# A change to a kernel

A Trainium2 kernel in Tile. Each change is traced through the code before it is run; then its result is given, and at the end why.

## The inputs

From the reference program:

~~~python
D_MODEL = 2048
BATCH = 1
SEQ = 512
DEPTH = 1
N_META = 16
CONV_K = 4
GDN_HEADS = 8
GDN_DK = 128
GDN_DV = 128
GDN_CHUNK = 64
GLA_HEADS = 4
GLA_DK = 128
GLA_DV = 256
GLA_CHUNK = 16
GLA_GATE_RANK = 16
GLA_GATE_NORMALIZER = 16.0
GDN_QK = GDN_HEADS * GDN_DK
GDN_V = GDN_HEADS * GDN_DV
GLA_QK = GLA_HEADS * GLA_DK
GLA_V = GLA_HEADS * GLA_DV
MIX_WIDTH = GDN_V + GLA_V
D_FF = -(-8 * D_MODEL // (3 * 256)) * 256
IN_SPLITS = (2 * GDN_QK + GDN_V, GDN_V, GDN_HEADS, GDN_HEADS, GLA_QK, GLA_QK, GLA_V, GLA_V, GLA_GATE_RANK)
D_IN = sum(IN_SPLITS)
IN_OFFSETS = tuple(int(i) for i in np.cumsum(IN_SPLITS)[:-1])
NORM_EPS = 1e-6
kernel_name = "hybrid_gdn_gla_meta_block"
_first_inputs = setup_inputs
_narrow_inputs = setup_inputs
~~~

The reference program's inputs, by name, type and shape:

~~~text
x: float32 [1, 512, 2048]
meta_tokens: float32 [16, 2048]
attn_norm_w: float32 [1, 2048]
w_in: float32 [1, 2048, 7200]
gdn_conv_w: float32 [1, 4, 3072]
gdn_a_log: float32 [1, 8]
gdn_dt_bias: float32 [1, 8]
gdn_norm_w: float32 [1, 128]
gla_gate_w2: float32 [1, 16, 512]
gla_gate_b: float32 [1, 512]
gla_norm_w: float32 [1, 256]
w_out: float32 [1, 2048, 2048]
ffn_norm_w: float32 [1, 2048]
w_gate: float32 [1, 2048, 5632]
w_up: float32 [1, 2048, 5632]
w_down: float32 [1, 5632, 2048]
final_norm_w: float32 [2048]
~~~

## The kernel

This version passes the check below. Parts that the changes do not touch are left out, as marked.

~~~python
import math
from contextlib import ExitStack
import concourse.bass as bass
import concourse.tile as tile
from concourse import mybir
from concourse.masks import make_identity
from concourse._compat import with_exitstack
F32 = mybir.dt.float32
F32R = mybir.dt.float32r
I32 = mybir.dt.int32
AF = mybir.ActivationFunctionType
ALU = mybir.AluOpType
AX = mybir.AxisListType.X
PSUM = bass.MemoryType.PSUM
DRAM = bass.MemoryType.DRAM
P = 128
D = 2048
KT = D // P
NM = 16
T = 512
NT = T // P
L = NM + T
HL = L // 2
DFF = 5632
EPS = 1e-6
GH, DK = 8, 128
LH = 4
O_Q, O_K, O_V, O_Z, O_A = 0, 1024, 2048, 3072, 4096
O_LQ, O_LK, O_LV, O_LR, O_LO = 4112, 4624, 5136, 6160, 7184
NCH = 5
AR = 21
TB = 11
RAW = 2
WB = 3
DMA_NS = (500, 3500)
SEM_NS = 140
WARM = 9
ORDER = "q0 k0 a0 v0 q1 k1 v1 q2 k2 v2 q3 k3 v3 Q0 V0 V1 Q1 V2 V3 z0 z1 z2 z3 R0 R1 R2 R3"
ZC = 1
EAGER = 1
LATE = 3
SPARE = 2
LIM = 6500
SP_CONV = 2
SP_GLA = 2
SQ = 1
SG = 1
INV = 2
PTB = 8
UB = 3
N2S = 22
KBLK = (12, 12, 10, 6, 4)
CS = [NM] + [P] * 4
CO = [0] + [NM + P * i for i in range(4)]
# ... lines 55 to 57 left out
    dma = 0.0
    chain = 0.0
class Paced:
    def __init__(self, eng, clock, fixed, rate):
        self.eng, self.clock, self.fixed, self.rate = eng, clock, fixed, rate
        self.end = 0.0
# ... lines 64 to 86 left out
):
    nc = tc.nc
    clock = Clock()
    V, A, G, PE, SP = (Paced(*a) for a in (
# ... lines 91 to 93 left out
    LN_EXP = "natural_log_exp_and_others"
    def pool(stack, name, **kw):
        return stack.enter_context(tc.tile_pool(name=name, bufs=kw.pop("bufs", 1), **kw))
    const = pool(ctx, "const")
    wp = pool(ctx, "wp")
# ... lines 99 to 106 left out
    def pd(name):
        return psD.tile([P, 512], F32, name=name, tag="d")
    def pm(name):
        return psM.tile([P, 512], F32, name=name, tag="m")
    live, promised = [0], [0]
    def ta(name, w=L):
        live[0] += 1
        return ar.tile([P, 536], F32, name=name, tag="a")[:, 0:w]
    def tb(name, dt=F32):
        return mx.tile([P, 2, P], dt, name=name, tag="b", bufs=TB)
    def two(ap):
        return ap.rearrange("p (h c) -> p h c", h=2)
    def flat(ap):
        return ap.rearrange("p a b -> p (a b)")
    tasks = []
    lim = [LIM]
    def tick():
        for t in list(tasks):
            if max(V.end, A.end) > clock.now + lim[0]:
                break
            if t[1] <= clock.now:
                step(t)
        clock.chain = clock.now
    def step(t):
        clock.chain = clock.now
        clock.dma = 0.0
        t[1] = math.inf
        try:
            t[1] = (next(t[0]) or 0) + max(clock.chain, clock.dma)
        except StopIteration:
            tasks.remove(t)
    def spawn(gen):
        tasks.append([gen, 0])
    def drain():
        while tasks:
            clock.now += 500
            tick()
    def need(ok):
        stop = clock.now + 1e6
        while not ok():
            assert clock.now < stop
            clock.now += 200
            tick()
    hooks = []
    flags = set()
    def until(f):
        while f not in flags:
            yield
    def free(n):
        live[0] -= n
    def room(n, spare):
        while live[0] + n > AR - spare:
            yield
    def room_now(n):
        promised[0] -= n
        need(lambda: live[0] + n <= AR)
    held = {}
    def acquire(tag, n=1):
        while held.get(tag, 0) >= n:
            yield
        held[tag] = held.get(tag, 0) + 1
    def release(tag):
        held[tag] -= 1
    granules = []
    state = {"dma": 0, "split": 0}
    def grow(i):
        while len(granules) <= i and jobs:
            next_job()
    def fetch(i, eng=A):
        grow(i)
        while state["dma"] <= min(i, len(granules) - 1):
            g = granules[state["dma"]]
            pl, tag, n = g.get("place", (None, "raw", RAW))
            g["raw"] = (pl or wp).tile([P, g["kk"], g["cols"]], F32, name="raw", tag=tag, bufs=n)
            for ap, c in g["loads"]:
                eng.dma_start(out=g["raw"][:, :, c:c + ap.shape[-1]], in_=ap)
            state["dma"] += 1
    def split(i):
        grow(i)
        while state["split"] <= min(i, len(granules) - 1):
            fetch(state["split"])
            g = granules[state["split"]]
            state["split"] += 1
            raw = g.pop("raw")
            if "split" in g:
                g["w"] = g["split"](raw)
                continue
            last_split()
            h = wp.tile([P, g["kk"], g["cols"]], F32R, name="wh", tag="wh", bufs=WB)
            l = wp.tile([P, g["kk"], g["cols"]], F32R, name="wl", tag="wl", bufs=WB)
            A.copy(out=h, in_=raw)
            V.tensor_tensor(out=l, in0=raw, in1=h.bitcast(F32), op=ALU.subtract)
            g["w"] = (h, l)
    def run_granules(a, b):
        for i in range(a, b):
            g = granules[i]
            split(i + WB - 2)
            fetch(i + WB + RAW - 2)
            for n, u in enumerate(g["units"]):
                u(*g["w"])
                clock.chain = clock.now
                if n == (5 if hooks else 0):
                    split(i + WB - 1)
                if hooks:
                    hooks.pop(0)()
                else:
                    tick()
            split(i + WB - 1)
            g.pop("w", None)
            if g["after"]:
                g["after"]()
    A.preload_act_table_set(LN_EXP)
    ident = const.tile([P, P], F32, name="ident")
    make_identity(nc, ident)
    onesR = const.tile([P, P], F32R, name="onesR")
    ones = onesR.bitcast(F32)
    one_c = const.tile([P, 1], F32, name="one_c")
    V.memset(one_c, 1.0)
    V.tensor_copy(out=onesR, in_=one_c.to_broadcast([P, P]))
    eps_c = const.tile([P, 1], F32, name="eps_c")
    V.memset(eps_c, EPS)
    eps_q = const.tile([P, 1], F32, name="eps_q")
    V.memset(eps_q, EPS * DK)
    colA = const.tile([P, P], F32, name="colA")
    colB = const.tile([P, 8], F32, name="colB")
    rowsA, rowsB = flat(tb("rowsA"))[:, 0:P], tb("rowsB")
    rowsB = flat(rowsB)[:, 0:P]
    mt = [mx.tile([P, 4, 2, P], F32, name="nt", tag="nt", bufs=2).rearrange("p a b c -> p (a b c)") for _ in range(2)]
    A.dma_start(out=rowsA[96:112], in_=attn_w.rearrange("o (r c) -> (o r) c", c=P))
    A.dma_start(out=rowsA[112:128], in_=ffn_w.rearrange("o (r c) -> (o r) c", c=P))
    A.dma_start(out=rowsA[0:96], in_=conv_w.rearrange("o i (t c) -> (o i t) c", c=P))
    for g in range(2):
        A.dma_start(out=mt[g][0:NM], in_=meta[:, 1024 * g:1024 * g + 1024])
    aw = colA[:, 96:112]
    fw = colA[:, 112:128]
    gdnw = colB[:, 0:1]
    tri = mx.tile([P, P], F32, name="tri")
    suR = mx.tile([P, P], F32R, name="suR")
    su = suR.bitcast(F32)
    hi64 = mx.tile([P, 1], F32, name="hi64")
    rowm = mx.tile([P, NCH], F32, name="rowm")
    bd32 = mx.tile([P, P], F32, name="bd32")
    lm = {s: mx.tile([P, 64], F32, name=f"lm{s}") for s in (1, 2, 4, 8, 16, 32, 64)}
    alog_b = mx.tile([P, GH], F32, name="alog_b")
    dtb_b = mx.tile([P, GH], F32, name="dtb_b")
    z64 = mx.tile([P, 2, P], F32, name="z64")
    z128 = mx.tile([P, 2, P], F32, name="z128")
    idd = dram.tile([33, 32], F32, name="idd", tag="idd", bufs=1)
    ntms = [mx.tile([32, 2, 32], F32, name=f"ntm{i}") for i in range(2)]
    def t_consts():
        G.affine_select(out=tri, in_=ones, pattern=[[1, P]], compare_op=ALU.is_ge, fill=0.0, base=0,
                        channel_multiplier=-1)
        G.tensor_tensor(out=suR, in0=ones, in1=tri, op=ALU.subtract)
        V.memset(hi64, 0.0)
        V.memset(hi64[64:128], 1.0)
# ... lines 262 to 267 left out
        def blocks(dst, step, w):
            n, m = dst.shape[1:]
            G.affine_select(out=dst, in_=ones[:, 0:n * m].rearrange("p (n m) -> p n m", m=m),
                            pattern=[[-step, n], [0, m]], compare_op=ALU.is_ge, fill=0.0, base=0, channel_multiplier=1)
            G.affine_select(out=dst, in_=dst, pattern=[[step, n], [0, m]], compare_op=ALU.is_ge, fill=0.0,
                            base=w - 1, channel_multiplier=-1)
        blocks(bd32.rearrange("p (n m) -> p n m", m=32), 32, 32)
        yield
        for s in (1, 2, 4, 8, 16, 32, 64):
            blocks(lm[s].rearrange("p (n s) -> p n s", s=s), 2 * s, s)
            yield
        V.memset(rowsB, 0.0)
        SP.dma_start(out=rowsB[0:1], in_=gdn_w)
        SP.dma_start(out=rowsB[1:3], in_=gla_w.rearrange("o (r c) -> (o r) c", c=P))
        SP.dma_start(out=rowsB[3:7], in_=gate_b.rearrange("o (r c) -> (o r) c", c=P))
        SP.dma_start(out=alog_b, in_=a_log[0].partition_broadcast(P))
        SP.dma_start(out=dtb_b, in_=dt_bias[0].partition_broadcast(P))
        SP.dma_start(out=idd[0:32, :], in_=ident[0:32, 0:32])
        SP.dma_start(out=idd[32:33, :], in_=ident[64:65, 0:32])
        yield
        cps = pm("cps")
        PE.transpose(out=cps[:, 0:P], in_=rowsB, identity=ident)
        V.tensor_copy(out=colB, in_=cps[:, 0:8])
        flags.add("consts")
    def rstd_of(dst, ssq, n):
        A.activation(out=dst, in_=ssq, func=AF.Ln, bias=eps_c[0:ssq.shape[0]], scale=1.0 / n)
        A.activation(out=dst, in_=dst, func=AF.Exp, scale=-0.5)
    def row_bcast(*jobs):
        for _, cols, dg in jobs:
            n, t = cols.shape
            V.tensor_tensor(out=dg[0:n, 0:t * n].rearrange("p (t n) -> p t n", n=n),
                            in0=ident[0:n, None, 0:n].to_broadcast([n, t, n]),
                            in1=cols.unsqueeze(2).to_broadcast([n, t, n]), op=ALU.mult)
        yield
        for dst, cols, dg in jobs:
            n, t = cols.shape
            ps = pm("rb")
            mm(out=ps[:, 0:t * n], lhsT=ones[0:n, :], rhs=dg[0:n, 0:t * n], start=True, stop=True)
            V.tensor_copy(out=dst, in_=ps[:, 0:t * n])
    nA = [npA.tile([P, 8, L], F32R, name=f"nA{i}") for i in range(2)]
    nB = [npB.tile([P, 8, L], F32R, name=f"nB{i}") for i in range(2)]
    def nk(k):
        return [(nA if k < 8 else nB)[i][:, k % 8, :] for i in range(2)]
    R1 = const.tile([P, L], F32, name="R1")
    xv = x.rearrange("b (t p) d -> p (b t) d", p=P)
    ssq = const.tile([P, NT, 4], F32, name="ssq")
    ssm4 = const.tile([NM, 4], F32, name="ssm4")
    ssm = const.tile([NM, 1], F32, name="ssm")
    rs4 = const.tile([P, NT], F32, name="rs4")
    xq = [[ta(f"x{g}_{t}", 512) for t in range(NT)] for g in range(4)]
    def load_x(g):
        for t in range(NT):
            SP.dma_start(out=xq[g][t], in_=xv[:, t, 512 * g:512 * g + 512])
    def n_meta():
        mps = pm("mps")
        for k in range(KT):
            PE.transpose(out=mps[:, NM * k:NM * k + NM], in_=mt[k // 8][0:NM, P * (k % 8):P * (k % 8) + P],
                         identity=ident[0:NM, 0:NM])
        mtmp = flat(tb("mtmp")).rearrange("p (k c) -> p k c", c=NM)
        V.tensor_tensor(out=mtmp, in0=mps[:, 0:256].rearrange("p (k c) -> p k c", c=NM),
                        in1=aw.unsqueeze(2).to_broadcast([P, KT, NM]), op=ALU.mult)
        for i, n in enumerate((nA, nB)):
            A.copy(out=n[0][:, :, 0:NM], in_=mtmp[:, 8 * i:8 * i + 8, :])
            V.tensor_tensor(out=n[1][:, :, 0:NM], in0=mtmp[:, 8 * i:8 * i + 8, :],
                            in1=n[0][:, :, 0:NM].bitcast(F32), op=ALU.subtract)
    n_done = [0]
    def n_tile(k):
        ps = pm("xT")
        for t in range(NT):
            PE.transpose(out=ps[:, P * t:P * t + P], in_=xq[k // 4][t][:, P * (k % 4):P * (k % 4) + P],
                         identity=ident)
        h, l = nk(k)
        A.activation(out=h[:, NM:L], in_=ps, func=AF.Copy, scale=aw[:, k:k + 1])
        V.scalar_tensor_tensor(out=l[:, NM:L], in0=ps, scalar=aw[:, k:k + 1], in1=h[:, NM:L].bitcast(F32),
                               op0=ALU.mult, op1=ALU.subtract)
        n_done[0] = k + 1
    def junk():
        return mx.tile([P, L], F32, name="sg1", tag="sg1", bufs=SG)[:, 0:512]
    def x_sq(g, t):
        A.activation(out=junk(), in_=xq[g][t], func=AF.Square, accum_out=ssq[:, t, g:g + 1])
    def m_sq(g):
        A.activation(out=junk()[0:NM], in_=mt[g // 2][0:NM, 512 * (g % 2):512 * (g % 2) + 512], func=AF.Square,
                     accum_out=ssm4[:, g:g + 1])
    def t_norm():
        V.tensor_reduce(out=rs4, in_=ssq, axis=AX, op=ALU.add)
        V.tensor_reduce(out=ssm, in_=ssm4, axis=AX, op=ALU.add)
        rstd_of(rs4, rs4, D)
        rstd_of(ssm, ssm, D)
        yield
        yield from row_bcast((R1[:, 0:NM], ssm, mx.tile([P, L], F32, name="dg", tag="sg1", bufs=SG)),
                             (R1[:, NM:L], rs4, mx.tile([P, L], F32, name="dg", tag="sq", bufs=SQ)))
        flags.add("R1")
    w_in_v = w_in[0].rearrange("(k p) c -> p k c", p=P)
    def job(loads, evac, full=True, cols=256, mw=P, kk=4, after=None, mid=None, begin=None, hv=None):
        nct = max(1, cols // P)
        hv = hv or ([(0, HL), (HL, L)] if full else [(NM, L)])
        bank = {}
        def unit(ct, k, i):
            def f(wh, wl):
                if k == 0:
                    if ct == 0 and begin:
                        begin()
                    bank[ct] = [pd("dn") for _ in hv]
                w_h, w_l = (w[:, i, mw * ct:mw * ct + mw] for w in (wh, wl))
                need(lambda: k < n_done[0])
                n_h, n_l = nk(k)
                for lhs, mov, pi in ((w_h, n_h, 0), (w_h, n_l, 1), (w_l, n_h, 2)):
                    for hi, (a, b) in enumerate(hv):
                        mm(out=bank[ct][hi][0:mw, 0:b - a], lhsT=lhs, rhs=mov[:, a:b],
                           start=(k == 0 and pi == 0), stop=(k == KT - 1 and pi == 2))
                if k == KT - 1:
                    need(lambda: "R1" in flags)
                    for hi, (a, b) in enumerate(hv):
                        evac(ct, bank[ct][hi][0:mw, 0:b - a], a, b)
            return f
        for g in range(KT // kk):
            granules.append(dict(
                loads=[(w_in_v[:, kk * g:kk * g + kk, c0:c0 + w], c) for c0, w, c in loads], kk=kk, cols=cols,
                units=[unit(ct, kk * g + i, i) for ct in range(nct) for i in range(kk)],
                after=after if g == KT // kk - 1 else mid if g == KT // kk // 2 - 1 else None))
    def r1_evac(dst):
        def ev(ct, ps, a, b):
            V.tensor_tensor(out=dst[ct][:, a:b], in0=ps, in1=R1[0:ps.shape[0], a:b], op=ALU.mult)
        return ev
    tokc = mx.tile([P, NCH, 32], F32, name="tokc")
    gT = mx.tile([P, NCH, GH], F32, name="gT")
    gTH = mx.tile([P, NCH, GH], F32R, name="gTH")
    gTL = mx.tile([P, NCH, GH], F32R, name="gTL")
    bT = mx.tile([P, NCH, GH], F32, name="bT")
    t1 = mx.tile([P, NCH, GH], F32, name="t1")
    t2 = mx.tile([P, NCH, GH], F32, name="t2")
    nea = mx.tile([P, GH], F32, name="nea")
    exg = mx.tile([P, 3, NCH, GH], F32, name="exg")
    neg_egc = mx.tile([P, NCH, GH], F32, name="neg_egc")
    abT = mx.tile([64, L], F32, name="abT")
    def ab_job():
        hv = [(0, HL), (HL, L)]
        bank = []
        def split_ab(raw):
            w = wp.tile([P, 8, 64], F32R, name="wab", tag="wh", bufs=WB)
            A.copy(out=w[:, :, 0:32], in_=raw)
            V.tensor_tensor(out=w[:, :, 32:64], in0=raw, in1=w[:, :, 0:32].bitcast(F32), op=ALU.subtract)
            return (w,)
        def unit(k):
            def f(w):
                if k == 0:
                    bank.extend(pd("dn") for _ in hv)
                n_h, n_l = nk(k)
                for rows, mov, first in ((32, n_l, False), (64, n_h, False)) if k else ((64, n_h, True), (32, n_l, False)):
                    for ps, (a, b) in zip(bank, hv):
                        mm(out=ps[0:rows, 0:HL], lhsT=w[:, k % 8, 0:rows], rhs=mov[:, a:b], start=first,
                           stop=(k == KT - 1 and rows == 64))
                if k == KT - 1:
                    for ps, (a, b) in zip(bank, hv):
                        V.tensor_tensor(out=abT[:, a:b], in0=ps[0:64, 0:HL], in1=R1[0:64, a:b], op=ALU.mult)
                    spawn(t_ab())
            return f
        for g in range(2):
            granules.append(dict(
                loads=[(w_in_v[:, 8 * g:8 * g + 8, c0:c0 + 16], c) for c0, c in ((O_LO, 0), (O_A, 16))],
                kk=8, cols=32, split=split_ab, units=[unit(8 * g + i) for i in range(8)], after=None))
    def t_ab():
        yield from until("consts")
        V.memset(tokc, 0.0)
        ps = pm("abt")
# ... lines 433 to 436 left out
        V.tensor_copy(out=tokc[0:NM, 0, :], in_=halves[0:NM, 0, 0:32])
        V.tensor_copy(out=tokc[:, 1:NCH, :], in_=halves[:, 1:NCH, 0:32])
        V.tensor_tensor(out=tokc[0:NM, 0, :], in0=tokc[0:NM, 0, :], in1=halves[0:NM, 0, 32:64], op=ALU.add)
        V.tensor_tensor(out=tokc[:, 1:NCH, :], in0=tokc[:, 1:NCH, :], in1=halves[:, 1:NCH, 32:64], op=ALU.add)
        bc = lambda ap: ap[:, None, :].to_broadcast([P, NCH, GH])
        V.tensor_tensor(out=t1, in0=tokc[:, :, 16:24], in1=bc(dtb_b), op=ALU.add)
        yield
        A.activation(out=t2, in_=t1, func=AF.Abs)
        A.activation(out=t2, in_=t2, func=AF.Exp, scale=-1.0)
        A.activation(out=t2, in_=t2, func=AF.Ln, bias=one_c)
        A.activation(out=nea, in_=alog_b, func=AF.Exp)
        A.activation(out=bT, in_=tokc[:, :, 24:32], func=AF.Exp, scale=-1.0)
        yield
        V.scalar_tensor_tensor(out=t1, in0=t1, scalar=0.0, in1=t2, op0=ALU.max, op1=ALU.add)
        V.scalar_tensor_tensor(out=t1, in0=t1, scalar=-1.0, in1=bc(nea), op0=ALU.mult, op1=ALU.mult)
        V.tensor_tensor(out=gT, in0=t1, in1=rowm.unsqueeze(2).to_broadcast([P, NCH, GH]), op=ALU.mult)
        V.tensor_scalar(out=bT, in0=bT, scalar1=1.0, scalar2=None, op0=ALU.add)
        V.reciprocal(out=bT, in_=bT)
        V.tensor_copy(out=gTH, in_=gT)
        V.tensor_tensor(out=gTL, in0=gT, in1=gTH.bitcast(F32), op=ALU.subtract)
        yield
        ps = pm("gc")
        for i, m in enumerate((tri, su, ones)):
            mm(out=ps[:, 40 * i:40 * i + 40], lhsT=m, rhs=flat(gT), start=True, stop=True)
        A.activation(out=exg.rearrange("p i c h -> p (i c h)"), in_=ps[:, 0:120], func=AF.Exp)
        V.tensor_scalar(out=neg_egc, in0=exg[:, 0], scalar1=-1.0, scalar2=None, op0=ALU.mult)
        flags.add("ab")
    OM = [None] * 16
    mixd = dram.tile([KT, P, T], F32, name="mixd", tag="mixd", bufs=1)
    def t_silu(t, w):
        yield from acquire("sg1", SG)
        sg = mx.tile([P, L], F32, name="sg1", tag="sg1", bufs=SG)[:, 0:w]
        A.activation(out=sg, in_=t, func=AF.Abs)
        yield
        A.activation(out=sg, in_=sg, func=AF.Exp, scale=-1.0)
        A.activation(out=sg, in_=sg, func=AF.Ln, bias=one_c)
        yield
        V.scalar_tensor_tensor(out=sg, in0=t, scalar=0.0, in1=sg, op0=ALU.min, op1=ALU.subtract)
        yield
        A.activation(out=sg, in_=sg, func=AF.Exp)
        yield
        V.tensor_tensor(out=t, in0=t, in1=sg, op=ALU.mult)
        release("sg1")
    def squares(t, w):
        sH = mx.tile([P, L], F32R, name="sqH", tag="sqH", bufs=SQ)[:, 0:w]
        sL = mx.tile([P, L], F32R, name="sqL", tag="sqL", bufs=SQ)[:, 0:w]
        sq = mx.tile([P, L], F32, name="sq", tag="sq", bufs=SQ)[:, 0:w]
        A.activation(out=sq, in_=t, func=AF.Square)
        A.copy(out=sH, in_=sq)
        yield
        V.tensor_tensor(out=sL, in0=sq, in1=sH.bitcast(F32), op=ALU.subtract)
        return sq, (sH, sL)
    pres = {}
    def gdn_job(j, gi):
        def begin():
            room_now(2)
            pres[j, gi] = [ta("pre", L + 3) for _ in range(2)]
            for p_ in pres[j, gi]:
                G.memset(p_[:, 0:3], 0.0)
        def ev(ct, ps, a, b):
            V.tensor_tensor(out=pres[j, gi][ct][:, 3 + a:3 + b], in0=ps, in1=R1[:, a:b], op=ALU.mult)
        hv = ((NM - 4, 270), (270, L)) if gi == 0 else None
        job([((O_Q, O_K, O_V)[gi] + 256 * j, 256, 0)], ev, begin=begin, hv=hv,
            after=lambda: flags.add(("pre", j, gi)))
    def t_conv(j, gi, h, res):
        t = 8 * gi + 2 * j + h
        yield from until(("pre", j, gi))
        pre = pres[j, gi][h]
        yield from room(1, SP_CONV)
        o = NM if gi == 0 else 0
        w = L - o
        res[h] = ta("acc")
        acc = res[h][:, o:L]
        A.activation(out=acc, in_=pre[:, o:L], func=AF.Copy, scale=colA[:, t:t + 1])
        yield
        for i in range(1, 4):
            V.scalar_tensor_tensor(out=acc, in0=pre[:, o + i:L + i], scalar=colA[:, 24 * i + t:24 * i + t + 1],
                                   in1=acc, op0=ALU.mult, op1=ALU.add)
            yield
        free(1)
        yield from t_silu(acc, w)
        if gi < 2:
            yield from acquire("sq", SQ)
            rs, pair = yield from squares(acc, w)
            yield
            hv = ((0, w),) if gi == 0 else ((0, HL), (HL, L))
            ps = [pm("l2")[:, 0:b - a] for a, b in hv]
            for i, t_ in enumerate(pair):
                for p_, (a, b) in zip(ps, hv):
                    mm(out=p_, lhsT=onesR, rhs=t_[:, a:b], start=(i == 0), stop=(i == 1))
            for p_, (a, b) in zip(ps, hv):
                if gi == 0:
                    A.activation(out=rs[:, a:b], in_=p_, func=AF.Ln, bias=eps_q, scale=float(DK))
                else:
                    A.activation(out=rs[:, a:b], in_=p_, func=AF.Ln, bias=eps_c)
            yield
            A.activation(out=rs, in_=rs, func=AF.Exp, scale=-0.5)
            yield
            V.tensor_tensor(out=acc, in0=acc, in1=rs, op=ALU.mult)
            release("sq")
        flags.add(("conv", j, gi, h))
    def blk(ap, odd):
        return ap.rearrange("p h (a b c) -> p h a b c", a=2, b=2)[:, :, :, odd, :]
    def t_pair(j):
# ... lines 541 to 545 left out
        for gi in range(2):
            for h in range(2):
                yield from until(("conv", j, gi, h))
        flags.add(("qk", j))
        yield from until("ab")
        dn = dram.tile([34, 32, 32], F32, name="dn", tag="dn")
        dy = dram.tile([34, 33, 32], F32, name="dy", tag="dy")
        yield from acquire("nt", 2)
        nt = mx.tile([P, 4, 2, P], F32, name="nt", tag="nt", bufs=2)
        ntm = ntms[j % 2]
        PTs = []
        def decays(c):
            n = CS[c]
            g2 = []
            for gx in (gTH, gTL):
                t = tb("g2", F32R)
                G.tensor_tensor(out=t[0:n, :, 0:n], in0=tri[0:n, None, 0:n].to_broadcast([n, 2, n]),
                                in1=gx[0:n, c, hs:hs + 2].bitcast(F32).unsqueeze(2).to_broadcast([n, 2, n]),
                                op=ALU.mult)
                g2.append(t)
            return g2
        g2 = decays(0)
        yield
        for c in range(NCH):
# ... lines 570 to 601 left out
            if c > 0:
                pt = mx.tile([P, 2, P], F32, name="pt", tag="pt", bufs=PTB)
# ... lines 604 to 616 left out
        bl = mx.tile([102, 32, 32], F32, name="bl", tag="bl")
        y = mx.tile([102, 11, 32], F32, name="y", tag="y")
        tmp = mx.tile([102, 128], F32, name="tmp", tag="tmp")
# ... lines 620 to 640 left out
        yc = mx.tile([P, 8, 32], F32, name="yc", tag="yc")
        xc = mx.tile([P, 8, 32], F32, name="xc", tag="xc")
        ym = mx.tile([32, 2, 32], F32, name="ym", tag="ym")
        for b in range(4):
            SP.dma_start(out=yc[32 * b:32 * b + 32], in_=dy[8 * b:8 * b + 8, 0:32].rearrange("x s c -> s x c"))
        SP.dma_start(out=ym, in_=dy[32:34, 0:32].rearrange("x s c -> s x c"))
        yield
        V.transpose(out=flat(xc), in_=flat(yc))
        bdv = bd32.rearrange("p (a b) -> p a b", b=32)
        S = mx.tile([P, 2, P], F32, name="S", tag="S")
        ready = {}
        def prepare(c):
            n, o = CS[c], CO[c]
            if c > 0:
                i = c - 1
                yx = mx.tile([P, 2, 320], F32, name="yx", tag="yx", bufs=2)
# ... lines 657 to 736 left out
        def t_prepare():
            for h in range(2):
                yield from until(("conv", j, 2, h))
            for c in range(NCH):
                if c > 1:
                    yield from until(("scanned", j, c - 2))
                yield from prepare(c)
                yield
                if c == NCH - 1:
                    free(2)
                flags.add(("prepared", j, c))
# ... lines 748 to 781 left out
    def gate_job(base, j, **kw):
        def begin():
            room_now(2)
            zss[base, j] = [ta("zt", T) for _ in range(2)]
        def ev(ct, ps, a, b):
            V.tensor_tensor(out=zss[base, j][ct], in0=ps, in1=R1[:, a:b], op=ALU.mult)
        kw.setdefault("after", lambda: flags.add(("z", base, j)))
        job([((O_Z if base == 0 else O_LR) + 256 * j, 256, 0)], ev, full=False, begin=begin, **kw)
# ... lines 790 to 803 left out
    def gla_qk_job(j):
        def beginq():
            room_now(4)
            lqk[j] = [ta("lq", T) for _ in range(2)], [ta("lk") for _ in range(2)]
        def evq(ct, ps, a, b):
            V.scalar_tensor_tensor(out=lqk[j][0][ct], in0=ps, scalar=float(DK) ** -0.5, in1=R1[:, a:b],
                                   op0=ALU.mult, op1=ALU.mult)
        def evk(ct, ps, a, b):
            V.tensor_tensor(out=lqk[j][1][ct][:, a:b], in0=ps, in1=R1[:, a:b], op=ALU.mult)
        job([(O_LQ + 256 * j, 256, 0)], evq, full=False, begin=beginq)
        job([(O_LK + 256 * j, 256, 0)], evk, after=lambda: flags.add(("lk", j)))
    def gla_v_job(h):
        def begin():
            room_now(2)
            lvs[h] = [ta("lv") for _ in range(2)]
        def ev(ct, ps, a, b):
            V.tensor_tensor(out=lvs[h][ct][:, a:b], in0=ps, in1=R1[:, a:b], op=ALU.mult)
        job([(O_LV + 256 * h, 256, 0)], ev, begin=begin, after=lambda: flags.add(("lv", h)))
    def t_gla(h):
# ... lines 823 to 842 left out
        A.activation(out=e, in_=e, func=AF.Exp, scale=-1.0)
        A.activation(out=e, in_=e, func=AF.Ln, bias=one_c)
        yield
        V.tensor_tensor(out=F, in0=F, in1=e, op=ALU.subtract)
# ... lines 847 to 854 left out
        V.tensor_tensor(out=scv, in0=ps.rearrange("p (c x) -> p c x", x=P),
                        in1=ident[:, None, :].to_broadcast([P, 4, P]), op=ALU.mult)
        yield from acquire("nt", 2)
        kst = mx.tile([P, 4, 2, P], F32, name="nt", tag="nt", bufs=2).rearrange("p a b c -> p (a b c)")
# ... lines 859 to 894 left out
        tot = mx.tile([P, 4], F32, name="tot", tag="tot", bufs=2)
        A.activation(out=tot, in_=F[:, NM + P - 1:L:P], func=AF.Exp, scale=1.0 / 16.0)
        A.activation(out=Gx, in_=Gx, func=AF.Exp, scale=1.0 / 16.0)
        A.activation(out=F[:, NM:L], in_=F[:, NM:L], func=AF.Exp, scale=1.0 / 16.0)
        V.tensor_tensor(out=k, in0=k, in1=Gx, op=ALU.mult)
        V.tensor_tensor(out=q, in0=q, in1=F[:, NM:L], op=ALU.mult)
# ... lines 901 to 909 left out
        def by_token(c):
            n, o = CS[c], CO[c]
            pt = pm("lT")
            for i, t in enumerate((k, v[0], v[1])):
                PE.transpose(out=pt[0:n, P * i:P * i + P], in_=t[:, o:o + n], identity=ident)
            kt, vf = flat(tb("lkt")), flat(tb("lvt"))
            A.copy(out=kt[0:n, 0:P], in_=pt[0:n, 0:P])
            A.copy(out=vf[0:n], in_=pt[0:n, P:3 * P])
            tok[c] = kt, vf
        S = flat(tb("lS"))
# ... lines 920 to 949 left out
    def mix_tile(k, pl, stage):
        h, l = (pl.tile([P, T], F32R, name=f"m{q}{k}") for q in "HL")
        SP.dma_start(out=stage, in_=mixd[k])
        def f():
            A.copy(out=h, in_=stage)
            V.tensor_tensor(out=l, in0=stage, in1=h.bitcast(F32), op=ALU.subtract)
            mH[k], mL[k] = h, l
        return f
# ... lines 958 to 971 left out
    def low_done():
        sNA.close()
        mixA = hbox["mixA"] = pool(sMA, "mixA", side="right")
        def stage():
            return ta("mst", T)
        def t_mixA():
            yield from room(3, 0)
            yield from mix_tiles(range(8), mixA, stage, lambda: free(1))
        spawn(t_mixA())
    jobs = ORDER.split()
    tiles = dict(q=2, k=2, v=2, a=0, Q=4, V=2, z=2, R=2)
# ... lines 983 to 1009 left out
    hbox = {}
    def tok_major(banks, wv, kbase, ktot, cb, pairs, done, new, used=lambda k: None):
        for g in range(ktot // 2):
            def unit(t, i, g=g):
                def f(wh, wl):
                    k = 2 * g + i
                    if k == 0:
                        banks[t] = new()
                    ts = slice(P * t, P * t + P)
                    need(lambda: pairs(k))
                    hi, lo = pairs(k)
                    for pi, (lhs, mov) in enumerate(((hi, wh), (lo, wh), (hi, wl))):
                        mm(out=banks[t], lhsT=lhs[:, ts], rhs=mov[:, i, :],
                           start=(k == 0 and pi == 0), stop=(k == ktot - 1 and pi == 2))
                    if t == NT - 1:
                        used(k)
                    if k == ktot - 1:
                        done(t, cb, banks[t])
                return f
# ... lines 1029 to 1032 left out
    def place():
        pl, tag = places.pop(0)
        return pl.tile([P, T], F32R, name="pl", tag=tag), (pl, tag)
    def t_places(n):
        while len(places) < n:
            yield
    def wo_used(k):
        places.extend([(mix_pool(k), f"m{q}{k}") for q in "HL"])
    ssh = const.tile([P, NT, 4], F32, name="ssh")
    s1c = const.tile([P, NT], F32, name="s1c")
    r2c = const.tile([P, NT], F32, name="r2c")
    R2 = R1[:, 0:T]
    hd = dram.tile([P, NT, D], F32, name="hd", tag="hd", bufs=1)
    def junk2():
        return hbox["st"].tile([P, T], F32, name="jk", tag="jk", bufs=3)
    def wo_done(t, cb, ps):
        need(lambda: ("h", cb) in flags)
        hv = hbox["h"][cb][t]
        V.tensor_tensor(out=hv, in0=hv, in1=ps, op=ALU.add)
        A.activation(out=junk2(), in_=hv, func=AF.Square, accum_out=ssh[:, t, cb:cb + 1])
    def t_h(cb):
        h = hbox["h"][cb] = [hbox["hq"].tile([P, T], F32, name="h", tag=f"h{cb % 2}{t}") for t in range(NT)]
        for t in range(NT):
            A.dma_start(out=h[t], in_=xv[:, t, T * cb:T * cb + T])
            if t % 2:
                yield
        flags.add(("h", cb))
    B = [None] * (KT // 2)
    def t_scale():
        s = s1c
        rstd_of(s, ssh[:, :, 0], T)
        dg = hbox["dg"] = hbox["up"].tile([P, NT, P], F32, name="dgs", tag="dgs")
        V.tensor_tensor(out=dg, in0=ident[:, None, :].to_broadcast([P, NT, P]),
                        in1=s.unsqueeze(2).to_broadcast([P, NT, P]), op=ALU.mult)
        yield
    def norm_steps():
        V.tensor_reduce(out=r2c, in_=ssh, axis=AX, op=ALU.add)
        V.reciprocal(out=s1c, in_=s1c)
# ... lines 1071 to 1073 left out
        V.tensor_tensor(out=r2c, in0=r2c, in1=s1c, op=ALU.mult)
        V.tensor_tensor(out=dg.rearrange("p (t n) -> p t n", n=P), in0=ident[:, None, :].to_broadcast([P, NT, P]),
                        in1=r2c.unsqueeze(2).to_broadcast([P, NT, P]), op=ALU.mult)
# ... lines 1077 to 1079 left out
        V.tensor_copy(out=R2, in_=ps)
        flags.add("R2")
        yield
    def t_n2(cb):
# ... lines 1084 to 1088 left out
        for j in (2 * cb, 2 * cb + 1):
            bt = hbox["up"].tile([P, 4, 256], F32, name="bt", tag="t4", bufs=2)
# ... lines 1091 to 1107 left out
            rt = hbox["up"].tile([P, 4, 256], F32, name="rt", tag="t4", bufs=2)
# ... lines 1109 to 1112 left out
            def high(*names):
                for n in names:
                    (p_, _), src = tiles_[n]
                    A.copy(out=p_[:, 0:256], in_=src)
            def low(*names):
                for n in names:
                    (p_, _), src = tiles_[n]
                    V.tensor_tensor(out=p_[:, 256:512], in0=src, in1=p_[:, 0:256].bitcast(F32), op=ALU.subtract)
# ... lines 1121 to 1146 left out
    KD = DFF // P
    NU = DFF // 128
    actd = dram.tile([KD, P, T], F32, name="actd", tag="actd", bufs=1)
    late = []
    def between():
        clock.chain = clock.now
        if late:
            late.pop(0)()
            clock.chain = clock.now
    def last_split():
        f = hbox.pop("split", None)
        if f:
            f()
    def split_up(raw):
# ... lines 1161 to 1163 left out
        ah = up.tile([P, 2, 3, P], F32R, name="ah", tag="ah", bufs=UB)
        al = up.tile([P, 2, 3, P], F32R, name="al", tag="al", bufs=UB)
        sh = wp.tile([P, 2, 4, P], F32R, name="sh", tag="wh", bufs=WB)
        sl = wp.tile([P, 2, 4, P], F32R, name="sl", tag="wl", bufs=WB)
        s = up.tile([P, 2, 4, P], F32, name="us", tag="us", bufs=2)
        A.copy(out=ah, in_=r[:, :, 1:4, :])
        clock.chain = clock.now
        V.tensor_tensor(out=s[:, :, 0:2, :], in0=r[:, :, 1:3, :], in1=r[:, :, 0:1, :].to_broadcast([P, 2, 2, P]),
                        op=ALU.subtract)
# ... lines 1173 to 1175 left out
        V.tensor_tensor(out=s[:, :, 2, :], in0=s[:, :, 1, :], in1=a11, op=ALU.add)
        between()
        V.tensor_tensor(out=s[:, :, 3, :], in0=a12, in1=s[:, :, 2, :], op=ALU.subtract)
        clock.chain = clock.now
        A.copy(out=sh, in_=s)
        clock.chain = clock.now
        def low():
            V.tensor_tensor(out=al, in0=r[:, :, 1:4, :], in1=ah.bitcast(F32), op=ALU.subtract)
            clock.chain = clock.now
            V.tensor_tensor(out=sl, in0=s, in1=sh.bitcast(F32), op=ALU.subtract)
# ... lines 1186 to 1188 left out
    PRODUCTS = (((5, 5), (2, 1)), ((3, 6), (4, 4)), ((1, 3), (6, 2)), ((0, 0),))
    sgs = {}
    def up_block(n):
        banks = []
        wv, c0 = (w_gate_v, w_up_v)[n % 2], 256 * (n // 2)
        def evac():
            def two_(ps):
                return ps.rearrange("p (a b) -> p a b", a=2)
            if n % 2 == 0:
                need(lambda: "R2" in flags)
                sgs[0] = hbox["up"].tile([P, 4, 256], F32, name="sg", tag="t4", bufs=2)
            cu = sgs[0] if n % 2 == 0 else hbox["up"].tile([P, 4, 256], F32, name="up", tag="t4", bufs=2)
            p1 = hbox["up"].tile([P, 1, 256], F32, name="p1", tag="p1")
# ... lines 1202 to 1221 left out
        def at_end():
            steps = evac()
            late.extend([lambda: next(steps)] * 5)
        for g in range(4):
            def unit(i, b, g=g):
                def f(w):
                    j = 2 * g + i
                    if j == 0:
                        if n == 1 and b == 0:
                            need(lambda: "hT" in flags)
                        banks.append((pd if n % 2 == 0 else pm)("ub"))
                    need(lambda: B[j])
                    for half, (wi, bi) in enumerate(PRODUCTS[b]):
                        (wh, wl), x_ = w[i][wi], B[j][bi][0]
                        out = banks[b][:, 256 * half:256 * half + 256]
                        for pi, (lhs, mov) in enumerate(((wh, x_[:, 0:256]), (wh, x_[:, 256:512]), (wl, x_[:, 0:256]))):
                            mm(out=out, lhsT=lhs, rhs=mov, start=(j == 0 and half == 0 and pi == 0),
                               stop=(j == KT // 2 - 1 and half == len(PRODUCTS[b]) - 1 and pi == 2))
                    if n == NU - 1 and b == 3:
                        places.extend(p_ for _, p_ in B[j])
                return f
# ... lines 1243 to 1252 left out
    ssf = const.tile([P, NT, 4], F32, name="ssf")
    rf = const.tile([P, NT], F32, name="rf")
# ... lines 1255 to 1257 left out
    def dn_done(t, cb, ps):
        need(lambda: ("hf", cb) in flags)
        hv = hbox["hf"][:, t, 512 * cb:512 * cb + 512]
        V.scalar_tensor_tensor(out=hv, in0=ps, scalar=r2c[:, t:t + 1], in1=hv, op0=ALU.mult, op1=ALU.add)
# ... lines 1262 to 1265 left out
        A.activation(out=junk2(), in_=hv, func=AF.Square, accum_out=ssf[:, t, cb:cb + 1])
# ... lines 1267 to 1270 left out
        V.tensor_tensor(out=hv, in0=hv, in1=fwb[:, 512 * cb:512 * cb + 512], op=ALU.mult)
# ... lines 1272 to 1279 left out
    def t_stream(what):
        pend = []
        what = list(what)
        def load(eng):
            src, dst, key = what.pop(0)
            raw = junk2()
            eng.dma_start(out=raw, in_=src)
            pend.append((raw, dst, key, clock.now + DMA_NS[1]))
            clock.dma = 0.0
        for _ in range(3):
            load(SP)
        yield from until("up")
        while what or pend:
            while what and len(pend) < 3:
                load(A)
            raw, dst, key, t = pend.pop(0)
            while clock.now < t:
                yield
            yield from t_places(2)
            (h, ph), (l, pl) = place(), place()
            A.copy(out=h, in_=raw)
            V.tensor_tensor(out=l, in0=raw, in1=h.bitcast(F32), op=ALU.subtract)
            dst[key] = h, l, ph, pl
            yield
    kb = [sum(KBLK[:i]) for i in range(len(KBLK) + 1)]
    LK = kb[-2]
    for k0, k1 in zip(kb[:-2], kb[1:-1]):
        def used(k, k0=k0):
            places.extend(acts[k0 + k][2:])
        for cb in range(4):
            tok_major({}, w_dn_v, k0, k1 - k0, cb, lambda k, k0=k0: (k0 + k in acts) and acts[k0 + k][0:2], dn_done,
                      lambda: pd("dwn"), used if cb == 3 else lambda k: None)
    def run_last():
        for t in range(NT):
            ts = slice(P * t, P * t + P)
            for cb in range(4):
                ps = pm("dwn")
                for k in range(LK, KD):
                    wh, wl = lw[k, cb][0:2]
                    hi, lo = acts[k][0:2]
                    for pi, (lhs, mov) in enumerate(((hi, wh), (lo, wh), (hi, wl))):
                        mm(out=ps, lhsT=lhs[:, ts], rhs=mov, start=(k == LK and pi == 0),
                           stop=(k == KD - 1 and pi == 2))
                dn_last(t, cb, ps)
    rest = granules[:]
    granules.clear()
    with tc.manual_schedule():
        load_x(0)
        fetch(0, SP)
        load_x(1)
        fetch(1, SP)
        load_x(2)
        load_x(3)
        warm = pm("warm")
        ones_w = mx.tile([P, L], F32R, name="ones_w", tag="sqH", bufs=SQ)[:, 0:512]
        V.tensor_copy(out=ones_w, in_=one_c.to_broadcast([P, 512]))
        for _ in range(WARM):
            mm(out=warm, lhsT=onesR, rhs=ones_w, start=True, stop=True)
        clock.now = clock.chain = 0.0
        cps = pm("cps")
        PE.transpose(out=cps[:, 0:P], in_=rowsA, identity=ident)
        V.tensor_copy(out=colA, in_=cps[:, 0:P])
        for k in range(2):
            n_tile(k)
        split(0)
        n_meta()
        for k in range(2, 4):
            n_tile(k)
        squares_left = [lambda g=g, t=t: x_sq(g, t) for g in range(4) for t in range(NT)]
        squares_left[8:8] = [lambda g=g: m_sq(g) for g in range(4)]
        for k in range(4, KT):
            hooks.append(lambda k=k: n_tile(k))
            hooks.append(lambda n=2 if k < 12 else 1: [squares_left.pop(0)() for _ in range(n) if squares_left])
        def start():
            while squares_left:
                squares_left.pop(0)()
            free(16)
            for t in [t_norm(), t_consts()] + [t_pair(j) for j in range(4)]:
                spawn(t)
            tick()
        hooks.append(start)
        for h in range(LH):
            spawn(t_gla(h))
        i = 0
        while jobs or i < state["in"]:
            run_granules(i, i + 1)
            i += 1
        n_in = state["in"]
        run_granules(n_in, n_in + 1)
        drain()
# ... lines 1370 to 1379 left out
        for g in up_granules[2::3]:
            g["place"] = (hbox["up"], "raw", 1)
        places.extend((n2p, f"n{i}") for i in range(N2S))
        def t_mixB():
            yield from mix_tiles(range(8, KT), mixB, junk2, lambda: None)
            yield from t_h(0)
            yield 5000
            yield from t_h(1)
        mix_pool = lambda k: hbox["mixA"] if k < 8 else mixB
        spawn(t_mixB())
        for cb in range(4):
# ... lines 1391 to 1405 left out
        h = hbox["hf"] = dp.tile([P, NT, D], F32, name="hf")
        fwb = hbox["fwb"] = dp.tile([P, D], F32, name="fwb")
        def load_h(cb, eng):
            for t in range(NT):
                eng.dma_start(out=h[:, t, 512 * cb:512 * cb + 512], in_=hd[:, t, 512 * cb:512 * cb + 512])
            flags.add(("hf", cb))
        def t_hf():
            load_h(0, SP)
            while len(acts) < KBLK[0]:
                yield
            for cb in range(1, 4):
                load_h(cb, A)
                yield 5000
            A.dma_start(out=fwb, in_=final_w.partition_broadcast(P))
# ... lines 1420 to 1425 left out
_INS = ['x', 'meta_tokens', 'attn_norm_w', 'w_in', 'gdn_conv_w', 'gdn_a_log', 'gdn_dt_bias', 'gdn_norm_w',
        'gla_gate_w2', 'gla_gate_b', 'gla_norm_w', 'w_out', 'ffn_norm_w', 'w_gate', 'w_up', 'w_down',
        'final_norm_w']
_OUTS = [((1, T, D), 'float32')]
def kernel(**inputs):
# ... lines 1431 to 1437 left out
    for name in _INS:
        a = _np.ascontiguousarray(inputs[name])
        arrays[f"in_{name}_dram"] = a
        args.append(nc.dram_tensor(f"in_{name}_dram", a.shape, _mybir.dt.from_np(a.dtype), kind="ExternalInput").ap())
    for i, (shape, dtype) in enumerate(_OUTS):
        dt = _mybir.dt.from_np(_np.dtype(dtype))
        args.append(nc.dram_tensor(f"out_{i}_dram", shape, dt, kind="ExternalOutput").ap())
# ... lines 1445 to 1450 left out
~~~

## The check

Each version is built for the chip and then run in the instruction-level simulator with its race detector on. The run must end, and the outputs must be finite and agree with the reference within bounds. A version can fail by a data race, a semaphore race, a deadlock, NaN or inf, wrong values, a read of memory that it has not written, or a refusal by the build. The simulator fills memory that was never written with NaN and refuses most reads of bytes that still belong to an earlier tile. Tile gives a tile its slot at its first write; tiles of one tag take their slots in the order in which the code first writes them, while other ready work may be reordered; a deadlock over slots is found when the kernel is built.

## Change 1, to the kernel above

~~~diff
--- before.py
+++ after.py
@@ -191,6 +191,8 @@
             if "split" in g:
                 g["w"] = g["split"](raw)
                 continue
+            if "w" in g:
+                continue
             last_split()
             h = wp.tile([P, g["kk"], g["cols"]], F32R, name="wh", tag="wh", bufs=WB)
             l = wp.tile([P, g["kk"], g["cols"]], F32R, name="wl", tag="wl", bufs=WB)
@@ -232,12 +234,8 @@
     rowsA, rowsB = flat(tb("rowsA"))[:, 0:P], tb("rowsB")
     rowsB = flat(rowsB)[:, 0:P]
     mt = [mx.tile([P, 4, 2, P], F32, name="nt", tag="nt", bufs=2).rearrange("p a b c -> p (a b c)") for _ in range(2)]
-    A.dma_start(out=rowsA[96:112], in_=attn_w.rearrange("o (r c) -> (o r) c", c=P))
-    A.dma_start(out=rowsA[112:128], in_=ffn_w.rearrange("o (r c) -> (o r) c", c=P))
-    A.dma_start(out=rowsA[0:96], in_=conv_w.rearrange("o i (t c) -> (o i t) c", c=P))
-    for g in range(2):
-        A.dma_start(out=mt[g][0:NM], in_=meta[:, 1024 * g:1024 * g + 1024])
-    aw = colA[:, 96:112]
+    rowsC = const.tile([16, P], F32, name="rowsC")
+    aw = const.tile([P, 16], F32, name="aw")
     fw = colA[:, 112:128]
     gdnw = colB[:, 0:1]
     tri = mx.tile([P, P], F32, name="tri")
@@ -277,6 +275,9 @@
             blocks(lm[s].rearrange("p (n s) -> p n s", s=s), 2 * s, s)
             yield
         V.memset(rowsB, 0.0)
+        V.memset(rowsA, 0.0)
+        SP.dma_start(out=rowsA[112:128], in_=ffn_w.rearrange("o (r c) -> (o r) c", c=P))
+        SP.dma_start(out=rowsA[0:96], in_=conv_w.rearrange("o i (t c) -> (o i t) c", c=P))
         SP.dma_start(out=rowsB[0:1], in_=gdn_w)
         SP.dma_start(out=rowsB[1:3], in_=gla_w.rearrange("o (r c) -> (o r) c", c=P))
         SP.dma_start(out=rowsB[3:7], in_=gate_b.rearrange("o (r c) -> (o r) c", c=P))
@@ -287,7 +288,9 @@
         yield
         cps = pm("cps")
         PE.transpose(out=cps[:, 0:P], in_=rowsB, identity=ident)
+        PE.transpose(out=cps[:, P:2 * P], in_=rowsA, identity=ident)
         V.tensor_copy(out=colB, in_=cps[:, 0:8])
+        V.tensor_copy(out=colA, in_=cps[:, P:2 * P])
         flags.add("consts")
     def rstd_of(dst, ssq, n):
         A.activation(out=dst, in_=ssq, func=AF.Ln, bias=eps_c[0:ssq.shape[0]], scale=1.0 / n)
@@ -315,9 +318,9 @@
     ssm = const.tile([NM, 1], F32, name="ssm")
     rs4 = const.tile([P, NT], F32, name="rs4")
     xq = [[ta(f"x{g}_{t}", 512) for t in range(NT)] for g in range(4)]
-    def load_x(g):
+    def load_x(g, a=0, b=512):
         for t in range(NT):
-            SP.dma_start(out=xq[g][t], in_=xv[:, t, 512 * g:512 * g + 512])
+            SP.dma_start(out=xq[g][t][:, a:b], in_=xv[:, t, 512 * g + a:512 * g + b])
     def n_meta():
         mps = pm("mps")
         for k in range(KT):
@@ -383,7 +386,8 @@
         for g in range(KT // kk):
             granules.append(dict(
                 loads=[(w_in_v[:, kk * g:kk * g + kk, c0:c0 + w], c) for c0, w, c in loads], kk=kk, cols=cols,
-                units=[unit(ct, kk * g + i, i) for ct in range(nct) for i in range(kk)],
+                units=[unit(ct, kk * g + i, i) for ct in range(nct) for i in range(kk)] if len(granules) >= KT // kk
+                else [unit(ct, kk * g + i, i) for i in range(kk) for ct in range(nct)],
                 after=after if g == KT // kk - 1 else mid if g == KT // kk // 2 - 1 else None))
     def r1_evac(dst):
         def ev(ct, ps, a, b):
@@ -500,6 +504,7 @@
             after=lambda: flags.add(("pre", j, gi)))
     def t_conv(j, gi, h, res):
         t = 8 * gi + 2 * j + h
+        yield from until("consts")
         yield from until(("pre", j, gi))
         pre = pres[j, gi][h]
         yield from room(1, SP_CONV)
@@ -1324,10 +1329,24 @@
     rest = granules[:]
     granules.clear()
     with tc.manual_schedule():
-        load_x(0)
-        fetch(0, SP)
+        grow(0)
+        g0 = granules[0]
+        raw0 = g0["raw"] = wp.tile([P, 4, 256], F32, name="raw", tag="raw", bufs=RAW)
+        g0["w"] = w0h, w0l = [wp.tile([P, 4, 256], F32R, name="w" + q, tag="w" + q, bufs=WB) for q in "hl"]
+        state["dma"] = 1
+        A.dma_start(out=rowsC, in_=attn_w.rearrange("o (r c) -> (o r) c", c=P))
+        load_x(0, 0, 256)
+        for g in range(2):
+            A.dma_start(out=mt[g][0:NM], in_=meta[:, 1024 * g:1024 * g + 1024])
+        w0v = g0["loads"][0][0]
+        for i in range(2):
+            A.dma_start(out=raw0[:, 2 * i:2 * i + 2, :], in_=w0v[:, 2 * i:2 * i + 2, :])
+        def split0(i):
+            A.copy(out=w0h[:, i, :], in_=raw0[:, i, :])
+            V.tensor_tensor(out=w0l[:, i, :], in0=raw0[:, i, :], in1=w0h[:, i, :].bitcast(F32), op=ALU.subtract)
+        load_x(0, 256, 512)
+        fetch(1, SP)
         load_x(1)
-        fetch(1, SP)
         load_x(2)
         load_x(3)
         warm = pm("warm")
@@ -1337,19 +1356,21 @@
             mm(out=warm, lhsT=onesR, rhs=ones_w, start=True, stop=True)
         clock.now = clock.chain = 0.0
         cps = pm("cps")
-        PE.transpose(out=cps[:, 0:P], in_=rowsA, identity=ident)
-        V.tensor_copy(out=colA, in_=cps[:, 0:P])
-        for k in range(2):
-            n_tile(k)
-        split(0)
+        PE.transpose(out=cps[:, 0:16], in_=rowsC, identity=ident[0:16, 0:16])
+        V.tensor_copy(out=aw, in_=cps[:, 0:16])
+        split0(0)
         n_meta()
-        for k in range(2, 4):
-            n_tile(k)
+        n_tile(0)
+        split0(1)
+        n_tile(1)
         squares_left = [lambda g=g, t=t: x_sq(g, t) for g in range(4) for t in range(NT)]
         squares_left[8:8] = [lambda g=g: m_sq(g) for g in range(4)]
-        for k in range(4, KT):
+        for k in range(2, KT):
             hooks.append(lambda k=k: n_tile(k))
-            hooks.append(lambda n=2 if k < 12 else 1: [squares_left.pop(0)() for _ in range(n) if squares_left])
+            if k < 4:
+                hooks.append(lambda k=k: split0(k))
+            else:
+                hooks.append(lambda n=2 if k < 12 else 1: [squares_left.pop(0)() for _ in range(n) if squares_left])
         def start():
             while squares_left:
                 squares_left.pop(0)()
~~~

### Trace

1. Hunks, in order.
 - `split()`: a granule that already has `"w"` is skipped after `g.pop("raw")`.
 - Setup: the five `A.dma_start` into `rowsA` and `mt` go; `rowsC` [16,128] and `aw` [128,16] join pool `const`.
 - `t_consts`: `rowsA` (tag "b") is zeroed and loaded on SP; a second transpose goes into `cps[:, P:2 * P]`; `colA` is copied out.
 - `load_x` takes a column range.
 - `job`: the first four granules order units by k, then ct.
 - `t_conv`: waits for flag "consts".
 - Start block: granule 0 gets `raw0` (tag "raw", 2 slots) and `w0h`/`w0l` (tags "wh"/"wl", 3 slots) by hand; `split0(i)` converts one k-slice at a time.
 - Hooks: `n_tile` for k = 2..15; `split0(2)` and `split0(3)` become hooks.

2. `aw`: who writes it before its first read? `PE.transpose(out=cps[:, 0:16], in_=rowsC, identity=ident[0:16, 0:16])` and then `V.tensor_copy(out=aw, in_=cps[:, 0:16])`, ahead of `n_meta()` and `n_tile(0)`. A [16,128] input with a 16x16 identity gives [128,16], the form `n_meta` also uses. `aw` starts at partition 0, legal as a [P,1] scalar. Growth is 512 + 64 bytes per partition; the total cannot be formed from the printed lines.

3. Does `colA` reach any reader unwritten? `t_conv` reads `colA[:, t:t + 1]` after `until("consts")`, and that flag is added after `V.tensor_copy(out=colA, ...)`. `fw` belongs to later stages; `t_n2` is partly left out, but phase one ends with `drain()`, by which time `t_consts` is finished. Rows 96..111 of `rowsA` have no DMA now, yet `V.memset(rowsA, 0.0)` covers all 128 rows, so the transpose meets no NaN.

4. Two fp32 transposes share bank `cps`. The Trainium skill's PSUM page says a clearing write clears bits and not data over the bank, so columns 0..127 survive the second transpose. Nothing accumulates there. Both are TensorE writes, and the copies follow them by data dependency.

5. `mt` (tag "nt") is now first written inside the schedule. Both tiles precede any `t_pair`, which is spawned only by `start`. Their readers, `n_meta` and `m_sq`, run before `start` finishes emptying `squares_left`. The two slots suffice.

6. `load_x(0, 0, 256)` then `load_x(0, 256, 512)` write disjoint halves of `xq[0][t]`. `n_tile(0)` and `n_tile(1)` read columns 0..255, `n_tile(2)` reads 256..383. The first-write order of tag "a" is still g = 0,1,2,3.

7. Unit order: `len(granules)` is 0,1,2,3 for the first job, so unit u = 2k + ct across 32 units. Before u = 0, `n_done` is 2. Before u = 4 (k = 2) the hooks popped are `n_tile(2)`, `split0(2)`, `n_tile(3)`, `split0(3)`: slice 2 and slice 3 of `w0h` are written in time. Middle, k = 8: u = 16, sixteen hooks popped, `n_tile` up to 9. Last, k = 15: u = 30; all 29 hooks are gone, `start` having run after u = 28, and `need(lambda: "R1" in flags)` ticks `t_norm`. The 20 squares match 8 x 2 + 4 x 1. Two `ct` values with two halves each keep four "d" banks open, as the old order did across four granules.

8. Bookkeeping of `state`: `state["dma"] = 1` by hand, then `fetch(1, SP)` makes it 2. Slots of tag "raw" are now full: `raw0` and granule 1's raw. Slots of "wh"/"wl": granule 0 has one each.

9. Now `run_granules(0, 1)` from its top, with WB = 3 and RAW = 2. `split(i + WB - 2)` is `split(1)`: granule 0 hits `if "w" in g: continue`; granule 1 gets `A.copy(out=h, in_=raw)` and the subtract, so all reads of raw 1 are in the code. `fetch(i + WB + RAW - 2)` is `fetch(3)`: `state["dma"]` is 2, so it takes granules 2 and 3, each with a fresh `wp.tile(... tag=tag, bufs=n)` and `eng.dma_start`, `eng` defaulting to `A`.

10. Which slots do they take? Tag "raw" has two. Granule 2 can have raw 1's slot, or else raw 0's. Granule 3 then needs the remaining one, and that includes raw 0's in either case, since granule 2's raw is not read until a later `split`. Has `raw0` been read out by then? The calls so far are `split0(0)` and `split0(1)`. `split0(2)` is the hook after unit 1 and `split0(3)` the hook after unit 3, both later in the code than `fetch(3)`. In the old code `split(0)` read all of raw 0 before `fetch(3)`, which is what kept RAW = 2 sufficient.

11. Could later work run ahead and free the slot? A release depends on every accessor of the tile, so raw 0 is released only after `A.copy(out=w0h[:, 3, :], ...)` and the subtract that follows it. Granule 3's load is issued by `A`, and that copy is a later instruction on `A`. ScalarE's queue is strict FIFO in the Trainium skill's tensor engine page, so with program order kept, the load waits for a copy queued behind it. The code sits under `tc.manual_schedule()`, whose implementation is not printed. The surrounding code works as if emission order were kept: `acquire`/`release`, `room` and `room_now` all hold back a tile until its predecessor's last use has been emitted. If Tile instead lifted the ready `split0` copies above the blocked DMA, the cycle would vanish, since those copies do not need granule 2 or 3. That is the one doubt.

12. Remaining places. `split0` reads slices of `raw0` that the two A DMAs wrote; `w0l[:, i, :]` subtracts the same slice of `w0h`. `split(2)` at n = 5 takes the third "wh" slot. `rowsA` and `rowsB` are first written after `mtmp` in tag "b", with 11 slots; `decays` waits for "ab", hence "consts". These hold.

13. Weighing: values, initialisation, PSUM and unit order close. The fault is in the "raw" ring: granule 3's load is written into the code before the last two reads of `raw0`, with two slots and the same issuing engine. With the schedule taken in code order, a slot cycle should be met when the kernel is built. Forecast: deadlock, with a pass possible only if the scheduler moves the copies ahead.

Verdict before the run: it deadlocks (chance of passing: 24 in 100).

### Result

The version deadlocked.

~~~text
DeadlockException: Deadlock detected!
Tile raw_260 (needed by I-261, InstDMACopy from kernel.py::80) is waiting for a slot of tag 'raw' (without tag= or offset=, a tile's tag is its name) of pool 'wp' (bufs=2); all of that tag's slots are held by raw_168, raw_258.
If the tiles on a line above must be live at the same time, raise bufs= for their tag or give some of them another tag.
  line 1466, in kernel: with _tile.TileContext(nc) as tc:
~~~

## Trying a fix

Step 10 (with 11) found it: raw_168 is raw0, raw_258 is granule 2's tile, and raw_260, stuck at I-261, is granule 3's. For the first granule, fetch(3) has to follow split0(3), emitted after unit 3, so unit 5's split point suits it.

~~~diff
--- before.py
+++ after.py
@@ -204,5 +204,5 @@
             g = granules[i]
             split(i + WB - 2)
-            fetch(i + WB + RAW - 2)
+            fetch(i + WB + RAW - (3 if hooks and i == 0 else 2))
             for n, u in enumerate(g["units"]):
                 u(*g["w"])
@@ -210,4 +210,5 @@
                 if n == (5 if hooks else 0):
                     split(i + WB - 1)
+                    fetch(i + WB + RAW - 2)
                 if hooks:
                     hooks.pop(0)()
~~~

At unit 5 every read of raw0 is in the code, and split(2) adds those of granule 2, so granule 3's load waits only on earlier work. Elsewhere the added fetch finds its granule already loaded and does nothing. No tile is added by the patch. What remains is the change's 576 bytes in const and faults in left-out lines that the deadlock may have hidden. Chance of passing: 84 in 100.

The patched version passed the check.

The pass confirms that granule 3's load, emitted ahead of the last reads of `raw0`, was the fault; neither hunk was run alone, nor was the version run on a chip. The patch cures it by emitting that load after unit 5. "fetch(3) has to follow split0(3)" is too strong: emitting `split(2)` before `fetch(3)` would free granule 2's slot, with three "wh" and "wl" slots. A larger `RAW` alone would not do: with 3, `fetch(i + WB + RAW - 2)` asks for granule 4 as well, and the ring is again one slot short. A third slot of tag "raw" with the fetch distance unchanged would hold `raw0` and granules 2 and 3, if the pool has the room.

## Why change 1 failed

The deciding rule is the language's: a slot is held until every accessor of its tile is done. Where the order of the code is kept on an engine, a load that waits for a slot therefore needs the reads on that same engine that free it earlier in the code, and here the build did not move the later ones ahead. In the original kernel `split(0)` emitted every read of granule 0's raw before this fetch.

On a chip. The build stops while the instructions are being ordered, so no program exists and nothing reaches a chip.

The trace in hindsight. Step 10 decided it, and step 9 supplied the arithmetic, 3 + 2 - 2 = 3 with `state["dma"]` at 2. Both hold.

Step 11 left one doubt, whether Tile under `tc.manual_schedule()`, whose implementation is not printed, would lift the copies over the blocked load. The message settles it: they were not lifted. That step also cited ScalarE's FIFO queue, which the message does not need, since the build itself stopped.

The failing run left the closures of steps 2 to 7 and 12 untested. The patched version keeps those lines, with `split(2)` still at `n == 5`, and passed with them.

To carry over. When a tile's reads are spread over later hooks, list the loads of the same tag emitted before the last such read, and check that the tag's `bufs` covers that tile together with all tiles then live.
